# A change to a kernel

A Trainium2 kernel in raw Bass. Each change is traced through the code before it is run; then its result is given, and at the end why.

## The inputs

From the reference program:

~~~python
D_MODEL = 1024
BATCH = 1
SEQ = 512
DEPTH = 1
RWKV_WIDTH = 512
HEAD_DIM = 64
N_HEADS = RWKV_WIDTH // HEAD_DIM
CONV_WIDTH = D_MODEL - RWKV_WIDTH
CONV_KERNEL = 31
CONV_PAD = CONV_KERNEL // 2
DECAY_LORA = 64
ICLR_LORA = 64
GATE_LORA = 160
N_DIR = 2
D_FF = 2816
LN_EPS = 1e-5
GN_EPS = 64e-5
NORM_EPS = 1e-12
DEEPNORM_ALPHA = (2.0 * DEPTH) ** 0.25
DEEPNORM_BETA = (8.0 * DEPTH) ** -0.25
SHIFT_COLS = 3 * RWKV_WIDTH + N_DIR * DECAY_LORA + N_DIR * ICLR_LORA + GATE_LORA
IN_COLS = SHIFT_COLS + 2 * CONV_WIDTH
RWKV_SPLITS = (RWKV_WIDTH, 2 * RWKV_WIDTH, 3 * RWKV_WIDTH,
               3 * RWKV_WIDTH + N_DIR * DECAY_LORA,
               3 * RWKV_WIDTH + N_DIR * DECAY_LORA + N_DIR * ICLR_LORA)
kernel_name = "hybrid_rwkv7_conformer_conv_deepnorm_encoder"
~~~

The reference program's inputs, by name, type and shape:

~~~text
x: float32 [1, 512, 1024]
ffn1_w_in: float32 [1, 1024, 5632]
ffn1_w_out: float32 [1, 2816, 1024]
w_in: float32 [1, 1024, 2976]
mu_prev: float32 [1, 1952]
mu_next: float32 [1, 1952]
w0: float32 [1, 2, 512]
w2: float32 [1, 2, 64, 512]
a0: float32 [1, 2, 512]
a2: float32 [1, 2, 64, 512]
g2: float32 [1, 160, 512]
k_k: float32 [1, 512]
k_a: float32 [1, 512]
r_k: float32 [1, 8, 64]
lnx_g: float32 [1, 512]
lnx_b: float32 [1, 512]
conv_dw: float32 [1, 31, 512]
conv_b: float32 [1, 512]
conv_ln_g: float32 [1, 512]
conv_ln_b: float32 [1, 512]
w_out: float32 [1, 1024, 1024]
ffn2_w_in: float32 [1, 1024, 5632]
ffn2_w_out: float32 [1, 2816, 1024]
ln1_g: float32 [1, 1024]
ln1_b: float32 [1, 1024]
ln2_g: float32 [1, 1024]
ln2_b: float32 [1, 1024]
ln3_g: float32 [1, 1024]
ln3_b: float32 [1, 1024]
~~~

## The kernel

This version passes the check below. Parts that the changes do not touch are left out, as marked.

~~~python
from contextlib import ExitStack
import math
import concourse.bass as bass
from concourse import mybir
F32 = mybir.dt.float32
F32R = mybir.dt.float32r
U8 = mybir.dt.uint8
ALU = mybir.AluOpType
ACT = mybir.ActivationFunctionType
P = 128
SEQ = 512
D_MODEL = 1024
D_FF = 2816
# ... lines 14 to 17 left out
KT = D_MODEL // P
FT = D_FF // P
JT = WIDTH // P
CHUNK = 128
NC = SEQ // CHUNK
MID = CHUNK // 2 - 1
LEVELS = 7
ALPHA = 2.0 ** 0.25
LN_EPS = 1e-5
# ... lines 27 to 36 stand in the diff
MIX_OUT = PROJ_IN + len(PROJ)
FFN2_IN = MIX_OUT + KT
FFN2_OUT = FFN2_IN + 2 * FT
N_ITEMS = FFN2_OUT + FT
# ... lines 41 to 52 left out
def encoder_block(nc, x_t, weights, params, lora, gate_tail, ident_c, head_ones_c, tri_c, level_c, out_t):
    spill = nc.dram_tensor("x1_spill", (P, KT * SEQ), F32, kind="Internal").ap()
    with ExitStack() as ctx:
# ... lines 56 to 63 left out
        head_ones = sb("head_ones", P)
# ... lines 65 to 77 left out
        x_hi = at("x_hi", 24576, KT * SEQ, F32R)
        x_lo = at("x_lo", 40960, KT * SEQ, F32R)
# ... lines 80 to 93 left out
        kk_t = at("kk_t", 73728, JT * SEQ)
# ... lines 95 to 99 left out
        wag_t = at("wag_t", 164352, 4 * SEQ)
        lora_s = at("lora_s", 172544, 4 * 512)
        tmp = at("tmp", 180736, 10 * SEQ)
# ... lines 103 to 113 left out
        state = at("state", 164352, 8 * P)
# ... lines 115 to 126 left out
        ps = [ctx.enter_context(nc.psum_tensor(f"bank{i}", [P, 512], F32)) for i in range(8)]
        def ch(t, j, n=1):
            return t[:, j * SEQ:(j + n) * SEQ]
# ... lines 130 to 135 left out
        hi_ready = sem("hi_ready")
        lo_ready = sem("lo_ready")
        weights_used = sem("weights_used")
        pairs_free = sem("pairs_free")
# ... lines 140 to 144 left out
        x_low = sem("x_low")
# ... lines 146 to 157 left out
        diag_set = sem("diag_set")
# ... lines 159 to 162 left out
        proj_free = [sem(f"proj_free{b}") for b in range(PROJ_BANKS)]
# ... lines 164 to 166 left out
        tile_done = sem("tile_done")
# ... lines 168 to 170 left out
        kk_in, kk_sq, kk_ss, kk_norm, kk_ready = (sem(n) for n in ("kk_in", "kk_sq", "kk_ss", "kk_norm", "kk_ready"))
        act_in, lora_mm, lora_act, gate_mm, gate_out = (
            sem(n) for n in ("act_in", "lora_mm", "lora_act", "gate_mm", "gate_out"))
        cum_ready, exp_ready, exp_used, mult_ready, prep_done, fac_in, fac_ready = (
            sem(n) for n in ("cum_ready", "exp_ready", "exp_used", "mult_ready", "prep_done", "fac_in", "fac_ready"))
# ... lines 176 to 188 left out
        stored = sem("stored")
        block = ctx.enter_context(nc.Block())
        turns = [(n, half) for n in range(NC) for half in range(2)]
        schedule = [("product", 0, p) for p in range(8)] + [("operand", 0, d) for d in range(2)]
# ... lines 193 to 201 stand in the diff
                        [("conv_root", 2), ("head_sum", 0), ("head_sum", 1)], [("conv_root", 3)],
                        [("head_var", 0), ("head_var", 1), ("conv_norm",)]]
                for before, stage in zip([[f] for f in fill[:7]] + side, stages):
                    schedule += before + [stage]
            elif i == len(turns):
                schedule += [("w", i - 1), ("conv_swish",), ("u", i - 1), ("conv_high",), ("mix_weights", 0),
                             ("head_root", 0)] + fill[3:7]
# ... lines 209 to 225 left out
        def nothing(*which):
            pass
        def e_buf(i):
            return ch(tmp, (3, 8)[i % 2])
# ... lines 230 to 237 left out
        def _(sp):
# ... lines 239 to 244 left out
            sp.dma_start(head_ones[:, :], head_ones_c).then_inc(consts_loaded, 16)
            sp.dma_start(tri[:, :], tri_c).then_inc(consts_loaded, 16)
            sp.dma_start(level_f[:, :], level_c).then_inc(consts_loaded, 16)
            with sp.Fori(1, N_ITEMS // 2) as t:
                for s in range(2):
                    g = t * 2
                    sp.wait_ge(hi_ready, g + (s - 1))
                    sp.wait_ge(lo_ready, g + (s - 1))
# ... lines 253 to 259 left out
        def _(pool):
# ... lines 261 to 263 left out
            pool.wait_ge(weights_used, 2 + PROJ_IN)
# ... lines 265 to 267 left out
            pool.dma_start(lora_s[:, 0:1536], lora).then_inc(lora_loaded, 16)
# ... lines 269 to 274 left out
        def _(pe):
            pe.sem_inc(weights_used, 2)
            pe.sem_inc(pairs_free, 2)
            for b in range(PROJ_BANKS):
                pe.sem_inc(proj_free[b], 1)
            def three(bank, s, k, high, low, start, stop):
                wh, wl = w_hi[s][:, k * P:(k + 1) * P], w_lo[s][:, k * P:(k + 1) * P]
# ... lines 282 to 287 stand in the diff
                for k in range(KT):
                    pe.wait_ge(x_low, KT * n_x + k + 1)
                    last = three(bank, s, k, ch(x_hi, k), ch(x_lo, k), k == 0, k == KT - 1)
                last.then_inc(weights_used, 1)
            def down_tile(g, s, f, high, low, first, last_one, order=range(KT), banks_read={}):
                pe.wait_ge(hi_ready, g + 1)
                pe.wait_ge(lo_ready, g + 1)
                for d in order:
                    if d in banks_read:
                        pe.wait_ge(*banks_read[d])
                    last = three(ps[d], s, d, high[:, bass.ds(f * SEQ, SEQ)], low[:, bass.ds(f * SEQ, SEQ)],
                                 first, last_one)
                    if last_one and d < KT - 1:
# ... lines 301 to 307 stand in the diff
                            up_tile(i * 4 + (in0 + 2 * s + part), part, ps[2 * s + part], 2 * e)
                pe.wait_ge(h_ready, FT * e + FT - 2)
                down_tile(out0, 0, 0, h_hi, h_lo, True, False, order=(4, 5, 6, 7, 0, 1, 2, 3),
                          banks_read={0: (h_ready, FT * (e + 1) - 1), 2: (h_ready, FT * (e + 1))})
                with pe.Fori(0, FT // 2 - 1) as i:
                    for s in (1, 0):
                        down_tile(i * 2 + (out0 + 2 - s), s, i * 2 + (2 - s), h_hi, h_lo, False, False)
                down_tile(out0 + FT - 1, 1, FT - 1, h_hi, h_lo, False, True)
            def layer_sums(n):
                for k in range(KT):
                    pe.wait_ge(ln_in, KT * n + k + 1)
                    last = pe.matmul(ps[0][:, :], ones[:, :], ch(y_ln, k), start=k == 0, stop=k == KT - 1)
                last.then_inc(ln_sum, 1)
                for k in range(KT):
                    pe.wait_ge(ln_squared, KT * n + k + 1)
                    last = pe.matmul(ps[1][:, :], ones[:, :], ch(sq_ln, k), start=k == 0, stop=k == KT - 1)
                last.then_inc(ln_var, 1)
            swiglu(FFN1_IN, FFN1_OUT, 0)
# ... lines 326 to 336 stand in the diff
                    pe.wait_ge(tile_done, 2)
                    pe.wait_ge(act_in, 1)
                    pe.wait_ge(kk_norm, JT)
                for d in range(2):
                    for what in range(2):
                        rows = slice(64 * d, 64 * d + 64)
                        i = 4 * j + 2 * d + what
                        if j >= 1:
                            pe.wait_ge(lora_act, i - 3)
# ... lines 346 to 377 stand in the diff
                if use:
                    pe.wait_ge(ring_free[b], use)
                return ps[b]
            def product(i, p):
# ... lines 382 to 384 left out
                bank = ring("product", i, p)
# ... lines 386 to 396 left out
            def ax_stage(i, m):
                for d in range(2):
# ... lines 399 to 405 left out
                    for u in range(4):
                        x_now = ident_r[:, :] if m == 0 else tile_of(tt_i if m == 1 else x_i, d, u)
                        last = pe.matmul(px[:, u * P:(u + 1) * P], tile_of(at_r, d, u), x_now, start=True, stop=True)
                    last.then_inc(lx_mm[d], 1)
            def xy_stage(i, m):
                for d in range(2):
# ... lines 412 to 418 left out
                    if m:
                        for u in range(4):
                            last = pe.matmul(px[:, u * P:(u + 1) * P], y_now[u], tile_of(tt_i, d, u),
                                             start=True, stop=True)
                        last.then_inc(xn_mm[d], 1)
                    for u in range(4):
                        last = pe.matmul(py[:, u * P:(u + 1) * P], tile_of(tt_i, d, u), y_now[u],
                                         start=True, stop=True)
                    last.then_inc(yn_mm[d], 1)
            def newton(i):
                n, half = turns[i]
                for d in range(2):
# ... lines 431 to 435 left out
                    for u in range(4):
                        last = pe.matmul(px[:, u * P:(u + 1) * P], prod(half, d, u, "qb"),
                                         tile_of(x_i, d, u).bitcast(F32), start=False, stop=True,
                                         skip_group_check=True)
                    last.then_inc(nw_mm[d], 1)
            def inverse(i):
                for d in range(2):
# ... lines 443 to 445 left out
                    for u in range(4):
                        last = pe.matmul(py[:, u * P:(u + 1) * P], tile_of(e_i, d, u),
                                         tile_of(y_i, d, u).bitcast(F32), start=True, stop=True)
                    last.then_inc(in_mm[d], 1)
            def tokens(i):
# ... lines 451 to 453 left out
                for k, t in enumerate((b_m, k_m)):
                    bank = ring("tokens", i, k=k)
                    for d in range(2):
                        for jj in range(2):
                            t0 = (d * JT + 2 * half + jj) * SEQ + chunk(n, d) * CHUNK
                            last = pe.transpose(bank[:, (2 * d + jj) * P:(2 * d + jj + 1) * P],
                                                t[:, t0:t0 + CHUNK], ident[:, :])
                    last.then_inc(tok_mm, 1)
# ... lines 462 to 476 left out
            def run_w(i):
# ... lines 478 to 485 left out
                for d, jj in pairs:
# ... lines 487 to 489 left out
                    for u in (2 * jj, 2 * jj + 1):
                        last = pe.matmul(ps[6][:, head_at(d, u)], prod(half, d, u, "qk"), v_of(i, d, u),
                                         start=n == 0, stop=True, skip_group_check=True)
                last.then_inc(w_mm, 1)
            def run_u(i):
# ... lines 495 to 498 left out
                for d in range(2):
                    for u in range(4):
                        c0 = unit(half, d, u) * P
                        last = pe.matmul(ps[6][:, head_at(d, u)], inv[:, c0:c0 + P], w_c[:, head_at(d, u)],
                                         start=True, stop=True)
                last.then_inc(u_mm, 1)
            def run_y(i, p):
# ... lines 506 to 514 left out
                for u in (2 * jj, 2 * jj + 1):
# ... lines 516 to 518 left out
                    last = pe.matmul(o, v_of(i, d, u), prod(half, d, u, "rk"), start=False, stop=True,
                                     skip_group_check=True)
                if p == len(pairs) - 1:
                    last.then_inc(y_mm, 1)
            def run_state(i):
# ... lines 524 to 528 left out
                for d, jj in pairs:
                    o, t = ps[7][:, pair_at(d, jj)], pair_at(d, jj)
                    pe.matmul(o, b_tok[:, t], u_c[:, t], start=True, stop=False)
                    last = pe.matmul(o, k_tok[:, t], v_of(i, d, 2 * jj, 2), start=False, stop=True)
                last.then_inc(s_mm, 1)
            def conv_sum():
                bank = ring("conv_sum")
                for j in range(JT):
                    pe.wait_ge(conv_done, j + 1)
                    last = pe.matmul(bank[:, :], ones[:, :], ch(conv_t, j), start=j == 0, stop=j == JT - 1)
                last.then_inc(cn_sum, 1)
            def conv_var():
                bank = ring("conv_var")
                for j in range(JT):
                    pe.wait_ge(cn_sq, j + 1)
                    last = pe.matmul(bank[:, :], ones[:, :], ch(cn_t, j), start=j == 0, stop=j == JT - 1)
                last.then_inc(cn_var, 1)
            def gate(j):
                bank = ring("gate", j)
                pe.matmul(bank[:, :], lora_s[:, 1024 + j * P:1024 + (j + 1) * P], ch(wag_t, 2), start=True, stop=False)
                pe.matmul(bank[:, :], lora_s[0:32, 1536 + j * P:1536 + (j + 1) * P], wag_t[0:32, 3 * SEQ:4 * SEQ],
                          start=False, stop=True).then_inc(gate_mm, 1)
            def head_sum(j):
                bank = ring("head_sum", j)
                pe.wait_ge(y_out, 2 * (len(turns) - 1 + j // 2))
                pe.matmul(bank[:, :], head_ones[:, :], ch(y_t, j), start=True, stop=True).then_inc(gn_sum, 1)
            def head_var(j):
# ... lines 556 to 562 stand in the diff
                     "head_sum": head_sum, "head_var": head_var, "head_root": nothing, "nothing": nothing}
            for what, *which in schedule:
                steps[what](*which)
            pe.wait_ge(inv_ready[0], len(turns))
# ... lines 567 to 580 left out
        def _(act):
            def high(g, s, turn):
                act.wait_ge(raw_landed[s], turn * 16 + 16)
                act.wait_ge(weights_used, g + 1)
                act.activation(w_hi[s][:, :], raw[s][:, :], ACT.Copy).then_inc(hi_ready, 1)
            def swiglu(in0, out0, e, last):
                with act.Fori(0, FT // 2) as i:
                    for s in range(2):
                        g = i * 4 + (in0 + 2 * s)
                        high(g + 2, 0, i * 2 + (in0 // 2 + s + 1))
                        act.wait_ge(weights_used, g + 3)
                        act.wait_ge(pairs_free, i * 2 + (s + 1 + FT * e))
                        act.activation(ch(sig, s), ps[2 * s][:, :], ACT.Sigmoid).then_inc(sig_ready, 1)
# ... lines 594 to 597 left out
            def norm(n):
                for k in range(KT):
                    act.wait_ge(ln_centered, KT * n + k + 1)
                    act.activation(ch(sq_ln, k), ch(y_ln, k), ACT.Square).then_inc(ln_squared, 1)
# ... lines 602 to 604 left out
                for k in range(KT):
# ... lines 606 to 608 left out
                    if n < 2:
                        act.activation(ch(x_hi, k), ch(y_ln, k), ACT.Identity, **gain).then_inc(x_high, 1)
            high(0, 0, 0)
            for k in range(KT):
                act.wait_ge(x_loaded[k // 2], 16)
                act.activation(ch(x_hi, k), ch(x32, k), ACT.Copy).then_inc(x_high, 1)
            high(1, 1, 0)
            act.wait_ge(consts_loaded, 80)
# ... lines 617 to 639 stand in the diff
                        .then_inc(lora_act, 1)
                    act.wait_ge(lora_mm, 4 * j + 2 * d + 2)
                    act.activation(ch(tmp, 5 * d + 1), ps[5 + 2 * d][:, :], ACT.Sigmoid, bias=col("a0", d * JT + j))\
                        .then_inc(lora_act, 1)
                    act.wait_ge(lora_act, 4 * j + 2 * d + 2)
                    act.activation(ch(tmp, 5 * d + 2), ch(tmp, 5 * d + 1), ACT.Identity, scale=col("k_a", j),
                                   bias=own[:, 16 + j:17 + j]).then_inc(mult_ready, 1)
            def decays(j):
                act.wait_ge(cum_ready, 2 * j + 2)
                for d in range(2):
                    past, before = ch(tmp, 5 * d + 4), ch(tmp, 5 * d)
                    sources = [(past, 1), (before, -1), (past, -1)] if d == 0 else \
                              [(before, -1), (past, 1), (before, 1)]
                    for w, (src, sign) in enumerate(sources):
                        i = 6 * j + 3 * d + w
# ... lines 655 to 664 stand in the diff
                g = PROJ_IN + q
                high(g + 2, q % 2, (g + 2) // 2) if g + 2 < MIX_OUT else None
                act.wait_ge(weights_used, g + 3)
                bank = ps[q % PROJ_BANKS]
                if what == "conv_gate":
                    act.activation(u_t[:, j * ULEN + PAD:j * ULEN + PAD + SEQ], bank[:, :], ACT.Sigmoid)\
                        .then_inc(proj_free[q % PROJ_BANKS], 1)
                elif what != "conv_value":
                    if what == "k" and j == 0:
                        act.wait_ge(spilled, 16)
                    dst = {"wd": (wag_t, 0), "ad": (wag_t, 1), "gd": (wag_t, 2 + j), "k": (k_t, j), "r": (r_t, j),
# ... lines 676 to 687 stand in the diff
            def xy_stage(i, m):
                for d in range(2):
                    if m:
                        act.wait_ge(xn_mm[d], i * (LEVELS - 1) + m)
# ... lines 692 to 694 left out
            def newton(i):
# ... lines 696 to 721 left out
            def conv_sum():
                for j in range(JT):
                    act.wait_ge(cn_cent, j + 1)
                    act.activation(ch(cn_t, j), ch(conv_t, j), ACT.Square).then_inc(cn_sq, 1)
# ... lines 726 to 732 left out
            def conv_norm():
# ... lines 734 to 737 left out
                for j in range(JT):
                    act.wait_ge(cn_z, j + 1)
                    act.activation(ch(cn_t, j), ch(conv_t, j), ACT.Sigmoid).then_inc(cn_sig, 1)
            def conv_high():
                for j in range(JT):
                    act.wait_ge(conv_out, j + 1)
                    act.activation(ch(x_hi, JT + j), ch(conv_t, j), ACT.Copy).then_inc(mix_high, 1)
# ... lines 745 to 754 left out
            def head_sum(j):
                act.wait_ge(gn_cent, j + 1)
                act.activation(ch(gn_sq_t, j), ch(y_t, j), ACT.Square).then_inc(gn_sq, 1)
            def head_var(j):
                b = ring_use[("head_var", j, 0)][0]
                act.wait_ge(gn_var, j + 1)
                act.activation(ch(gn_std_t, j), ps[b][:, :], ACT.Sqrt, scale=1.0 / HEAD, bias=eps[3][:, :])\
# ... lines 762 to 768 stand in the diff
                     "gate": gate, "head_sum": head_sum, "head_var": head_var, "head_root": nothing,
                     "nothing": nothing}
            for what, *which in schedule:
                steps[what](*which)
            for k in range(KT):
                if k < JT:
                    act.wait_ge(gn_norm, k + 1)
                    act.activation(ch(y_t, k), ch(y_t, k), ACT.Identity, scale=col("lnx_g", k), bias=col("lnx_b", k))\
# ... lines 777 to 779 left out
                if k < JT:
                    act.wait_ge(mix_in, k + 1)
                    act.activation(ch(x_hi, k), ch(y_t, k), ACT.Copy).then_inc(mix_high, 1)
# ... lines 783 to 786 left out
        def _(dve):
            own_steps = [0]
            def step(ins):
                own_steps[0] += 1
                ins.then_inc(vec, 1)
                dve.wait_ge(vec, own_steps[0])
            def low(g, s):
                dve.wait_ge(hi_ready, g + 1)
                dve.tensor_tensor(w_lo[s][:, :], raw[s][:, :], w_hi[s][:, :].bitcast(F32), ALU.subtract)\
                    .then_inc(lo_ready, 1)
            def swiglu(in0, out0, e, last):
                with dve.Fori(0, FT // 2) as i:
                    for s in range(2):
# ... lines 800 to 803 left out
                        dve.tensor_tensor(ch(h_raw, s), ps[2 * s][:, :], ch(sig, s), ALU.mult).then_inc(gated, 1)
                        low(g + 3, 1)
                        dve.wait_ge(weights_used, g + 4)
                        dve.wait_ge(gated, pair + 1)
                        dve.tensor_tensor(ch(h_raw, s), ps[2 * s + 1][:, :], ch(h_raw, s), ALU.mult)\
                            .then_inc(pairs_free, 1)
                        dve.wait_ge(pairs_free, pair + 3)
                        f = bass.ds(i * (2 * SEQ) + s * SEQ, SEQ)
                        dve.tensor_copy(h_hi[:, f], ch(h_raw, s)).then_inc(h_high, 1)
# ... lines 813 to 827 stand in the diff
                        .then_inc(ln_centered, 1)
                dve.wait_ge(ln_std, n + 1)
                dve.reciprocal(rstd[:, :], std[:, :]).then_inc(ln_rstd, 1)
                dve.wait_ge(ln_rstd, n + 1)
                for k in range(KT + 2):
                    if k < KT:
                        dve.tensor_tensor(ch(y_ln, k), ch(y_ln, k), rstd[:, :], ALU.mult).then_inc(ln_norm, 1)
                    if n < 2 and k >= 2:
                        dve.wait_ge(x_high, KT * (n + 1) + k - 1)
                        dve.tensor_tensor(ch(x_lo, k - 2), ch(x32, k - 2), ch(x_hi, k - 2).bitcast(F32), ALU.subtract)\
                            .then_inc(x_low, 1)
# ... lines 839 to 843 left out
            for k in range(KT):
                dve.wait_ge(x_high, k + 1)
                dve.tensor_tensor(ch(x_lo, k), ch(x32, k), ch(x_hi, k).bitcast(F32), ALU.subtract).then_inc(x_low, 1)
# ... lines 847 to 849 left out
            dve.tensor_copy(ident_r[:, :], ident[:, :]).then_inc(diag_set, 1)
            dve.tensor_scalar(two_r[:, :], ident[:, :], 2.0, None, ALU.mult).then_inc(diag_set, 1)
            dve.tensor_scalar(minus_r[:, :], ident[:, :], -1.0, None, ALU.mult).then_inc(diag_set, 1)
            p0, n0 = PAR["mu_prev"], PAR["mu_next"]
            step(dve.tensor_tensor(own[:, 0:16], par[:, p0:p0 + 16], par[:, n0:n0 + 16], ALU.add))
            dve.tensor_scalar(own[:, 0:16], own[:, 0:16], -1.0, 1.0, ALU.mult, ALU.add).then_inc(own_set, 1)
# ... lines 856 to 860 left out
            def tap(j, k):
                window = u_t[:, j * ULEN + k:j * ULEN + k + SEQ]
                weight = par[:, PAR["conv_dw"] + k * JT + j:PAR["conv_dw"] + k * JT + j + 1]
                if k == 0:
                    step(dve.tensor_scalar(ch(conv_t, j), window, weight, col("conv_b", j), ALU.mult, ALU.add))
                elif k < TAPS - 1:
                    step(dve.scalar_tensor_tensor(ch(conv_t, j), window, weight, ch(conv_t, j), ALU.mult, ALU.add))
# ... lines 868 to 881 stand in the diff
                    dve.wait_ge(mult_ready, 2 * j + d + 1)
                    step(dve.tensor_tensor_scan(cum, h_reset[:, :], rate, 0.0, ALU.mult, ALU.add))
                    step(dve.tensor_tensor(p_view, c_view, c_view[:, :, MID:MID + 1].to_broadcast([P, NC, CHUNK]),
                                           ALU.subtract))
                    f0 = (d * JT + j) * (NC - 1)
                    dve.tensor_tensor(fac[:, f0:f0 + NC - 1].rearrange("p (c a) -> p c a", a=1),
                                      p_view[:, 0:NC - 1, CHUNK - 1:CHUNK], c_view[:, 1:NC, MID:MID + 1],
                                      ALU.add).then_inc(fac_in, 1)
# ... lines 890 to 897 stand in the diff
                    i = 6 * j + 3 * d
                    dve.wait_ge(exp_ready, i + 1)
                    dve.tensor_tensor(b_m[:, slot:slot + SEQ], a, e_buf(i), ALU.mult)
                    dve.tensor_tensor(k_m[:, slot:slot + SEQ], kd, e_buf(i), ALU.mult).then_inc(exp_used, 1)
                    dve.wait_ge(exp_ready, i + 2)
                    dve.scalar_tensor_tensor(q_view[:, :, 0, :], ch(kk_t, j).rearrange("p (c t) -> p c t", c=NC), -1.0,
                                             e_buf(i + 1).rearrange("p (c t) -> p c t", c=NC), ALU.mult, ALU.mult)\
                        .then_inc(exp_used, 1)
                    dve.wait_ge(exp_ready, i + 3)
                    dve.tensor_tensor(q_view[:, :, 1, :], ch(r_t, j).rearrange("p (c t) -> p c t", c=NC),
                                      e_buf(i + 2).rearrange("p (c t) -> p c t", c=NC), ALU.mult)\
                        .then_inc(exp_used, 1)
                    dve.wait_ge(exp_used, i + 3)
                    if d:
                        step(dve.tensor_tensor(ch(k_t, j), ch(tmp, 2), kd, ALU.add))
                        dve.scalar_tensor_tensor(ch(k_t, j), ch(k_t, j), col("r_k", j), ch(r_t, j),
# ... lines 914 to 923 stand in the diff
                g = PROJ_IN + q
                low(g + 2, q % 2) if g + 2 < MIX_OUT else None
                bank, free = ps[q % PROJ_BANKS], proj_free[q % PROJ_BANKS]
                if what == "conv_value":
                    dve.wait_ge(weights_used, g + 3)
                    dve.wait_ge(proj_free[(q - 1) % PROJ_BANKS], 2 + q // PROJ_BANKS)
# ... lines 930 to 932 left out
                    dve.sem_inc(tile_done, 1)
                elif what != "conv_gate":
# ... lines 935 to 940 left out
                    step(dve.scalar_tensor_tensor(later, bank[:, 0:SEQ - 1], col("mu_prev", m), later,
                                                  ALU.mult, ALU.add))
                    step(dve.scalar_tensor_tensor(earlier, bank[:, 1:SEQ], col("mu_next", m), earlier,
                                                  ALU.mult, ALU.add))
                    dve.sem_inc(free, 1)
# ... lines 946 to 954 stand in the diff
                n, half = turns[i]
                d, u = divmod(p, 4)
                b = ring_use[("product", i, p, 0)][0]
# ... lines 958 to 965 left out
            def operand(i, d):
# ... lines 967 to 976 left out
            def ax_stage(i, m):
                for d in range(2):
                    dve.wait_ge(lx_mm[d], i * LEVELS + m + 1)
                    l0 = (d * LEVELS + m) * P
                    dve.tensor_tensor(tt_i[:, d * 512:(d + 1) * 512].rearrange("p (u s) -> p u s", u=4),
                                      ps[2 + d][:, :].rearrange("p (u s) -> p u s", u=4),
                                      level[:, l0:l0 + P].rearrange("p (a s) -> p a s", a=1).to_broadcast([P, 4, P]),
                                      ALU.mult).then_inc(t_ready[d], 1)
            def xy_stage(i, m):
                some_taps((3, 3, 3, 2, 0, 1, 2)[m])
            def newton(i):
# ... lines 988 to 990 left out
            def run_y(i, p):
# ... lines 992 to 995 left out
                for d in range(2):
                    dst = y_t[:, 2 * half * SEQ:(2 * half + 2) * SEQ].rearrange("p (j c t) -> p j c t", j=2, c=NC)[
                        :, :, chunk(n, d), :]
                    src = ps[7][:, 2 * d * CHUNK:(2 * d + 2) * CHUNK].rearrange("p (j t) -> p j t", j=2)
                    if n < NC // 2:
                        dve.tensor_copy(dst, src).then_inc(y_out, 1)
                    else:
                        dve.tensor_tensor(dst, src, dst, ALU.add).then_inc(y_out, 1)
            def run_state(i):
# ... lines 1005 to 1014 left out
                for d in range(2):
                    for jj in range(2):
                        f = (d * JT + 2 * half + jj) * (NC - 1) + (n if d == 0 else NC - 2 - n)
                        c0 = (2 * d + jj) * P
                        dve.scalar_tensor_tensor(now[:, c0:c0 + P], s_new[:, c0:c0 + P], fac[:, f:f + 1],
                                                 head_ones[:, :], ALU.mult, ALU.mult).then_inc(s_out, 1)
            def conv_sum():
                b = ring_use[("conv_sum", 0)][0]
                dve.wait_ge(cn_sum, 1)
                for j in range(JT):
                    dve.scalar_tensor_tensor(ch(conv_t, j), ps[b][:, :], -1.0 / WIDTH, ch(conv_t, j),
                                             ALU.mult, ALU.add).then_inc(cn_cent, 1)
                dve.wait_ge(cn_cent, JT)
                dve.sem_inc(ring_free[b], 1)
            def conv_root(p):
                if p == 0:
                    dve.wait_ge(cn_root, 1)
                part = slice(p * P, (p + 1) * P)
                step(dve.reciprocal(ch(cn_std, 1)[:, part], ch(cn_std, 0)[:, part]))
            def conv_norm():
                for j in range(JT):
                    dve.tensor_tensor(ch(conv_t, j), ch(conv_t, j), ch(cn_std, 1), ALU.mult).then_inc(cn_norm, 1)
            def conv_swish():
                for j in range(JT):
                    dve.wait_ge(cn_sig, j + 1)
                    dve.tensor_tensor(ch(conv_t, j), ch(conv_t, j), ch(cn_t, j), ALU.mult).then_inc(conv_out, 1)
# ... lines 1041 to 1047 left out
            def head_sum(j):
                b = ring_use[("head_sum", j, 0)][0]
                dve.wait_ge(gn_sum, j + 1)
                dve.scalar_tensor_tensor(ch(y_t, j), ps[b][:, :], -1.0 / HEAD, ch(y_t, j), ALU.mult, ALU.add)\
                    .then_inc(gn_cent, 1)
                dve.wait_ge(gn_cent, j + 1)
                dve.sem_inc(ring_free[b], 1)
            def head_root(j):
# ... lines 1056 to 1062 stand in the diff
                     "gate": nothing, "head_sum": head_sum, "head_var": nothing, "head_root": head_root,
                     "nothing": nothing}
            for what, *which in schedule:
                steps[what](*which)
            for k in range(KT):
                if k < JT - 1:
                    head_root(k + 1)
                if k < JT:
# ... lines 1071 to 1077 stand in the diff
                        .then_inc(mix_low, 1)
            dve.wait_ge(reloaded, 16)
            norm(1, FFN2_IN, x_back, ALPHA)
            swiglu(FFN2_IN, FFN2_OUT, 1, 1)
            norm(2, N_ITEMS, x32, 2 * ALPHA)
def kernel(**inputs):
# ... lines 1084 to 1121 left out
    lora = np.ascontiguousarray(np.concatenate(
# ... lines 1123 to 1125 left out
    src, dst = np.arange(CHUNK)[:, None], np.arange(CHUNK)[None, :]
# ... lines 1127 to 1149 left out
~~~

## The check

Each version is built for the chip and then run in the instruction-level simulator with its race detector on. The run must end, and the outputs must be finite and agree with the reference within bounds. A version can fail by a data race, a semaphore race, a deadlock, NaN or inf, wrong values, a read of memory that it has not written, or a refusal by the build. The simulator fills memory that was never written with NaN and refuses most reads of bytes that still belong to an earlier tile.

## Change 1, to the kernel above

~~~diff
--- before.py
+++ after.py
@@ -27,10 +27,12 @@
 GN_EPS = 64e-5
 NORM_EPS = 1e-12
 KAPPA = math.exp(-0.5)
-PROJ = [("wd", 0), ("ad", 0), ("gd", 0), ("gd", 1)]
-PROJ += [("k", j) for j in range(JT)] + [("r", j) for j in range(JT)] + [("v", j) for j in range(JT)]
+PROJ = [("wd", 0), ("ad", 0)] + [("k", j) for j in range(JT)] + [("gd", 0), ("gd", 1)]
+PROJ += [("r", j) for j in range(JT)] + [("v", j) for j in range(JT)]
 PROJ += [(w, j) for j in range(JT) for w in ("conv_gate", "conv_value")]
 PROJ_BANKS = 4
+FIRST_K = PROJ.index(("k", 0))
+RATES_AT = (10, 13, 16, 20)
 FFN1_IN = 0
 FFN1_OUT = FFN1_IN + 2 * FT
 PROJ_IN = FFN1_OUT + FT
@@ -193,9 +195,9 @@
         for i in range(len(turns) + 1):
             stages = [(what, i, m) for m in range(LEVELS) for what in ("ax", "xy")] + [("newton", i), ("inverse", i)]
             fill = [("w", i - 1), ("u", i - 1), ("tokens", i - 1)] + [("y", i - 1, p) for p in range(4)] \
-                if i else [("nothing",)] * 7
+                if i else [("values", j) for j in range(JT)] + [("bonus", j) for j in range(JT - 1)]
             ahead = [("product", i + 1, p) for p in range(8)] if i + 1 < len(turns) else [("nothing",)] * 8
-            fill += ahead[:2] + [("state", i - 1) if i else ("nothing",)] + ahead[2:]
+            fill += ahead[:2] + [("state", i - 1) if i else ("bonus", JT - 1)] + ahead[2:]
             if i == len(turns) - 1:
                 side = [[("conv_sum",)], [("gate", 0)], [("conv_var",)], [("gate", 1)],
                         [("gate", 2), ("conv_root", 0)], [("gate", 3), ("conv_root", 1)],
@@ -282,6 +284,15 @@
                 pe.matmul(bank[:, :], wh, high, start=start, stop=False)
                 pe.matmul(bank[:, :], wh, low, start=False, stop=False)
                 return pe.matmul(bank[:, :], wl, high, start=False, stop=stop)
+            def up_pair(g, bank0, bank1, n_x):
+                pe.wait_ge(hi_ready, g + 2)
+                pe.wait_ge(lo_ready, g + 2)
+                for k in range(KT):
+                    pe.wait_ge(x_low, KT * n_x + k + 1)
+                    for s, bank in enumerate((bank0, bank1)):
+                        last = three(bank, s, k, ch(x_hi, k), ch(x_lo, k), k == 0, k == KT - 1)
+                        if k == KT - 1:
+                            last.then_inc(weights_used, 1)
             def up_tile(g, s, bank, n_x):
                 pe.wait_ge(hi_ready, g + 1)
                 pe.wait_ge(lo_ready, g + 1)
@@ -301,7 +312,12 @@
                         last.then_inc(sums_done, 1)
                 last.then_inc(weights_used, 1)
             def swiglu(in0, out0, e):
-                with pe.Fori(0, FT // 2) as i:
+                pe.wait_ge(pairs_free, FT * e + 1)
+                up_pair(in0, ps[0], ps[1], 2 * e)
+                pe.wait_ge(pairs_free, FT * e + 2)
+                for part in range(2):
+                    up_tile(in0 + 2 + part, part, ps[2 + part], 2 * e)
+                with pe.Fori(1, FT // 2) as i:
                     for s in range(2):
                         pe.wait_ge(pairs_free, i * 2 + (s + 1 + FT * e))
                         for part in range(2):
@@ -326,11 +342,9 @@
             pe.wait_ge(ones_set, 1)
             pe.wait_ge(consts_loaded, 80)
             layer_sums(0)
-            def kk_sums():
-                for j in range(JT):
-                    pe.wait_ge(kk_sq, j + 1)
-                    pe.matmul(ps[4 + j][:, :], head_ones[:, :], ch(tmp, j), start=True, stop=True)\
-                        .then_inc(kk_ss, 1)
+            def kk_sums(j):
+                pe.wait_ge(kk_sq, j + 1)
+                pe.matmul(ps[4 + j][:, :], head_ones[:, :], ch(tmp, j), start=True, stop=True).then_inc(kk_ss, 1)
             def lora(j):
                 if j == 0:
                     pe.wait_ge(lora_loaded, 32)
@@ -346,32 +360,36 @@
                         pe.matmul(ps[4 + i % 4][:, :], lora_s[rows, 512 * what + j * P:512 * what + (j + 1) * P],
                                   wag_t[rows, what * SEQ:(what + 1) * SEQ], start=True, stop=True)\
                             .then_inc(lora_mm, 1)
-            between = {9: [kk_sums], 11: [lambda: lora(0)], 13: [lambda: lora(1)], 15: [lambda: lora(2)],
-                       17: [lambda: lora(3)]}
-            for q in range(len(PROJ)):
+            pe.wait_ge(proj_free[0], 1)
+            pe.wait_ge(proj_free[1], 1)
+            up_pair(PROJ_IN, ps[0], ps[1], 1)
+            for q in range(2, len(PROJ)):
                 b = q % PROJ_BANKS
                 pe.wait_ge(proj_free[b], q // PROJ_BANKS + 1)
                 up_tile(PROJ_IN + q, q % 2, ps[b], 1)
-                for more in between.get(q, []):
-                    more()
-            pe.wait_ge(lora_act, 16)
-            pe.wait_ge(tile_done, 16)
-            for j in range(JT):
+                if 0 <= q - FIRST_K - 2 < JT:
+                    kk_sums(q - FIRST_K - 2)
+                if q + 1 in RATES_AT:
+                    lora(RATES_AT.index(q + 1))
+            pe.wait_ge(prep_done, 2 * JT)
+            pe.wait_ge(diag_set, 3)
+            for b in range(PROJ_BANKS):
+                pe.wait_ge(proj_free[b], len(PROJ) // PROJ_BANKS + 1)
+            def values(j):
+                if j == 0:
+                    pe.wait_ge(lora_act, 4 * 4)
+                    pe.wait_ge(tile_done, 16)
                 if j >= 2:
                     pe.wait_ge(vtok_out, j - 1)
                 for c in range(NC):
                     last = pe.transpose(ps[6 + j % 2][:, c * P:(c + 1) * P],
                                         v_t[:, j * SEQ + c * CHUNK:j * SEQ + (c + 1) * CHUNK], ident[:, :])
                 last.then_inc(vtok_mm, 1)
-            for j in range(JT):
+            def bonus(j):
                 pe.wait_ge(vtok_out, j + 3) if j < 2 else pe.wait_ge(bonus_out, j - 1)
                 pe.wait_ge(bonus_in, j + 1)
                 pe.matmul(ps[6 + j % 2][:, :], head_ones[:, :], ch(k_t, j), start=True, stop=True)\
                     .then_inc(bonus_mm, 1)
-            pe.wait_ge(prep_done, 2 * JT)
-            pe.wait_ge(diag_set, 3)
-            for b in range(PROJ_BANKS):
-                pe.wait_ge(proj_free[b], len(PROJ) // PROJ_BANKS + 1)
             head_rows = [slice(0, 64), slice(64, 128)]
             def ring(*step, k=0):
                 b, use = ring_use[(*step, k)]
@@ -556,7 +574,7 @@
                 bank = ring("head_var", j)
                 pe.wait_ge(gn_sq, j + 1)
                 pe.matmul(bank[:, :], head_ones[:, :], ch(gn_sq_t, j), start=True, stop=True).then_inc(gn_var, 1)
-            steps = {"product": product, "operand": nothing, "ax": ax_stage, "xy": xy_stage, "newton": newton,
+            steps = {"values": values, "bonus": bonus, "product": product, "operand": nothing, "ax": ax_stage, "xy": xy_stage, "newton": newton,
                      "inverse": inverse, "tokens": tokens, "w": run_w, "u": run_u, "y": run_y, "state": run_state,
                      "conv_sum": conv_sum, "conv_var": conv_var, "conv_root": nothing, "conv_norm": nothing, "conv_swish": nothing,
                      "conv_high": nothing, "conv_low": nothing, "mix_weights": nothing, "gate": gate,
@@ -617,23 +635,22 @@
             act.wait_ge(eps_set, 4)
             swiglu(FFN1_IN, FFN1_OUT, 0, 0)
             norm(0)
-            def wag_functions():
-                act.wait_ge(tile_done, 4)
+            def decay_tanh():
+                act.wait_ge(tile_done, 1)
                 act.activation(ch(wag_t, 0), ch(wag_t, 0), ACT.Tanh).then_inc(act_in, 1)
-                act.activation(ch(wag_t, 2, 2), ch(wag_t, 2, 2), ACT.Sigmoid).then_inc(act_in, 1)
-            def kk_squares():
-                for j in range(JT):
-                    act.wait_ge(kk_in, j + 1)
-                    act.activation(ch(tmp, j), ch(kk_t, j), ACT.Square).then_inc(kk_sq, 1)
-            def kk_roots():
-                for j in range(JT):
-                    act.wait_ge(kk_ss, j + 1)
-                    act.activation(ch(tmp, j), ps[4 + j][:, :], ACT.Sqrt).then_inc(kk_norm, 1)
+            def kk_square(j):
+                act.wait_ge(kk_in, j + 1)
+                act.activation(ch(tmp, j), ch(kk_t, j), ACT.Square).then_inc(kk_sq, 1)
+            def kk_root(j):
+                act.wait_ge(kk_ss, j + 1)
+                act.activation(ch(tmp, j), ps[4 + j][:, :], ACT.Sqrt).then_inc(kk_norm, 1)
             def rates(j):
                 if j:
                     act.wait_ge(prep_done, 2 * j)
                 else:
-                    act.wait_ge(kk_ready, 1)
+                    act.wait_ge(kk_ready, JT)
+                    act.wait_ge(tile_done, 2 + JT + 2)
+                    act.activation(ch(wag_t, 2, 2), ch(wag_t, 2, 2), ACT.Sigmoid).then_inc(act_in, 1)
                 for d in range(2):
                     act.wait_ge(lora_mm, 4 * j + 2 * d + 1)
                     act.activation(ch(tmp, 5 * d), ps[4 + 2 * d][:, :], ACT.Sigmoid, bias=col("w0", d * JT + j))\
@@ -655,10 +672,6 @@
                         if i >= 2:
                             act.wait_ge(exp_used, i - 1)
                         act.activation(e_buf(i), src, ACT.Exp, scale=sign * KAPPA).then_inc(exp_ready, 1)
-            between = {4: [wag_functions], 8: [kk_squares], 10: [kk_roots]}
-            for j in range(JT):
-                between[12 + 2 * j] = [lambda j=j: rates(j)]
-                between[13 + 2 * j] = [lambda j=j: decays(j)]
             act.wait_ge(own_set, 2)
             parts = 0
             for q, (what, j) in enumerate(PROJ):
@@ -676,12 +689,21 @@
                            "v": (v_t, j)}[what]
                     m = MU[what, j]
                     act.activation(ch(*dst), bank[:, :], ACT.Identity, scale=own[:, m:m + 1]).then_inc(proj_part, 1)
-                for more in between.get(q, []):
-                    more()
+                if q == 1:
+                    decay_tanh()
+                if 0 <= q - FIRST_K - 1 < JT:
+                    kk_square(q - FIRST_K - 1)
+                if 0 <= q - FIRST_K - 3 < JT:
+                    kk_root(q - FIRST_K - 3)
+                if q in RATES_AT:
+                    rates(RATES_AT.index(q))
+                if q - 1 in RATES_AT:
+                    decays(RATES_AT.index(q - 1))
             act.wait_ge(fac_in, 2 * JT)
             act.activation(fac[:, :], fac[:, :], ACT.Exp, scale=-KAPPA).then_inc(fac_ready, 1)
-            act.wait_ge(prep_done, 2 * JT)
-            for j in range(JT):
+            def values(j):
+                if j == 0:
+                    act.wait_ge(prep_done, 2 * JT)
                 act.wait_ge(vtok_mm, j + 1)
                 act.activation(v_tok[:, :].rearrange("p (c w) -> p c w", c=NC)[:, :, j * P:(j + 1) * P],
                                ps[6 + j % 2][:, :].rearrange("p (c w) -> p c w", c=NC), ACT.Copy).then_inc(vtok_out, 1)
@@ -762,7 +784,7 @@
                     .then_inc(gn_std, 1)
                 act.wait_ge(gn_std, j + 1)
                 act.sem_inc(ring_free[b], 1)
-            steps = {"product": nothing, "operand": nothing, "ax": nothing, "xy": xy_stage, "newton": newton,
+            steps = {"values": values, "bonus": nothing, "product": nothing, "operand": nothing, "ax": nothing, "xy": xy_stage, "newton": newton,
                      "inverse": inverse, "tokens": tokens, "w": run_w, "u": run_u, "y": nothing, "state": nothing,
                      "conv_sum": conv_sum, "conv_var": conv_var, "conv_root": nothing, "conv_norm": conv_norm,
                      "conv_swish": nothing, "conv_high": conv_high, "conv_low": nothing, "mix_weights": mix_weights,
@@ -813,15 +835,19 @@
                         dve.wait_ge(h_high, pair + 1)
                         dve.tensor_tensor(h_lo[:, f], ch(h_raw, s), h_hi[:, f].bitcast(F32), ALU.subtract)\
                             .then_inc(h_ready, 1)
-                with dve.Fori(0, FT // 2 - last) as i:
+                with dve.Fori(0, FT // 2 - 1) as i:
                     for s in range(2):
                         low(i * 2 + (out0 + 2 + s), s)
+                if not last:
+                    low(out0 + FT, 0)
             def norm(n, items_done, x, residual):
                 for k in range(KT):
                     dve.wait_ge(sums_done, (KT - 1) * n + k + 1) if k < KT - 1 else \
                         dve.wait_ge(weights_used, 2 + items_done)
                     dve.scalar_tensor_tensor(ch(y_ln, k), ch(x, k), residual, ps[k][:, :], ALU.mult, ALU.add)\
                         .then_inc(ln_in, 1)
+                if n < 2:
+                    low(items_done + 1, 1)
                 dve.wait_ge(ln_sum, n + 1)
                 for k in range(KT):
                     dve.scalar_tensor_tensor(ch(y_ln, k), ps[0][:, :], -1.0 / D_MODEL, ch(y_ln, k), ALU.mult, ALU.add)\
@@ -868,14 +894,15 @@
                 else:
                     dve.scalar_tensor_tensor(ch(conv_t, j), window, weight, ch(conv_t, j), ALU.mult, ALU.add)\
                         .then_inc(conv_done, 1)
-            def kk_normalized():
-                dve.wait_ge(kk_norm, JT)
-                step(dve.tensor_scalar(ch(tmp, 0, 4), ch(tmp, 0, 4), NORM_EPS, None, ALU.max))
-                step(dve.reciprocal(ch(tmp, 0, 4), ch(tmp, 0, 4)))
-                dve.tensor_tensor(kk_t[:, :], kk_t[:, :], ch(tmp, 0, 4), ALU.mult).then_inc(kk_ready, 1)
-                dve.wait_ge(kk_ready, 1)
-            def sums(j):
-                for d in range(2):
+            def kk_normalized(j):
+                dve.wait_ge(kk_norm, j + 1)
+                step(dve.tensor_scalar(ch(tmp, j), ch(tmp, j), NORM_EPS, None, ALU.max))
+                step(dve.reciprocal(ch(tmp, j), ch(tmp, j)))
+                dve.tensor_tensor(ch(kk_t, j), ch(kk_t, j), ch(tmp, j), ALU.mult).then_inc(kk_ready, 1)
+            def sums(j, directions):
+                for d in directions:
+                    if j == 0 and d == 0:
+                        dve.wait_ge(kk_ready, JT)
                     rate, a, kd, cum, past = (ch(tmp, 5 * d + i) for i in range(5))
                     c_view = cum.rearrange("p (c t) -> p c t", c=NC)
                     p_view = past.rearrange("p (c t) -> p c t", c=NC)
@@ -890,8 +917,8 @@
                     dve.tensor_tensor(rate, past, rate, ALU.subtract).then_inc(cum_ready, 1)
                     step(dve.tensor_tensor(kd, kd, ch(k_t, j), ALU.mult))
                     step(dve.tensor_tensor(a, a, ch(kk_t, j), ALU.mult))
-            def operands(j):
-                for d in range(2):
+            def operands(j, directions):
+                for d in directions:
                     a, kd = ch(tmp, 5 * d + 1), ch(tmp, 5 * d + 2)
                     slot = (d * JT + j) * SEQ
                     q_view = qr[:, 2 * slot:2 * slot + 2 * SEQ].rearrange("p (c w t) -> p c w t", c=NC, w=2)
@@ -914,10 +941,12 @@
                                                  ALU.mult, ALU.mult).then_inc(bonus_in, 1)
                         dve.wait_ge(bonus_in, j + 1)
                     dve.sem_inc(prep_done, 1)
-            between = {11: [kk_normalized]}
-            for j in range(JT):
-                between[12 + 2 * j] = [lambda j=j: sums(j)]
-                between[13 + 2 * j] = [lambda j=j: operands(j)]
+            between = {FIRST_K + 4 + j: [(kk_normalized, j)] for j in range(JT)}
+            for j, q in enumerate(RATES_AT):
+                end = (RATES_AT + (len(PROJ),))[j + 1]
+                for at_q, part in ((q, (sums, j, (0,))), (q + 1, (sums, j, (1,))), (q + 2, (operands, j, (0,))),
+                                   (min(q + 3, end - 1), (operands, j, (1,)))):
+                    between.setdefault(at_q, []).append(part)
             parts = 0
             dve.wait_ge(pads_set, 2 * JT)
             for q, (what, j) in enumerate(PROJ):
@@ -946,9 +975,9 @@
                     dve.sem_inc(tile_done, 1)
                     if what == "k":
                         dve.tensor_scalar(ch(kk_t, j), ch(k_t, j), col("k_k", j), None, ALU.mult).then_inc(kk_in, 1)
-                for more in between.get(q, []):
-                    more()
-            for j in range(JT):
+                for part, *which in between.get(q, []):
+                    part(*which)
+            def bonus(j):
                 dve.wait_ge(bonus_mm, j + 1)
                 dve.tensor_tensor(ch(v_t, j), ps[6 + j % 2][:, :], ch(v_t, j), ALU.mult).then_inc(bonus_out, 1)
             def product(i, p):
@@ -1056,7 +1085,7 @@
                 dve.wait_ge(gn_std, j + 1)
                 step(dve.reciprocal(ch(gn_std_t, j), ch(gn_std_t, j)))
                 dve.tensor_tensor(ch(y_t, j), ch(y_t, j), ch(gn_std_t, j), ALU.mult).then_inc(gn_norm, 1)
-            steps = {"product": product, "operand": operand, "ax": ax_stage, "xy": xy_stage, "newton": newton,
+            steps = {"values": nothing, "bonus": bonus, "product": product, "operand": operand, "ax": ax_stage, "xy": xy_stage, "newton": newton,
                      "inverse": inverse, "tokens": nothing, "w": nothing, "u": nothing, "y": run_y, "state": run_state,
                      "conv_sum": conv_sum, "conv_var": nothing, "conv_root": conv_root, "conv_norm": conv_norm,
                      "conv_swish": conv_swish, "conv_high": nothing, "conv_low": conv_low, "mix_weights": mix_weights,
@@ -1071,7 +1100,7 @@
                     dve.wait_ge(gn_z, k + 1)
                     step(dve.tensor_tensor(ch(y_t, k), ch(y_t, k), ch(v_t, k), ALU.add))
                     dve.tensor_tensor(ch(y_t, k), ch(y_t, k), ch(gate_t, k), ALU.mult).then_inc(mix_in, 1)
-                low(MIX_OUT + 2 + k, k % 2)
+                low(MIX_OUT + 2 + k, k % 2) if k < KT - 1 else None
                 if k < JT:
                     dve.wait_ge(mix_high, JT + k + 1)
                     dve.tensor_tensor(ch(x_lo, k), ch(y_t, k), ch(x_hi, k).bitcast(F32), ALU.subtract)\
~~~

### Trace

1. Hunks in order.
 - PROJ is reordered; FIRST_K and RATES_AT = (10, 13, 16, 20) are added.
 - The first pass of `fill` gets `values` and `bonus` steps (PSUM banks 6 and 7).
 - `up_pair` is added on the PE, and `swiglu` peels its first trip (ps[0..3], `pairs_free`, `weights_used`).
 - PE `kk_sums(j)` is split per j, `lora(j)` moves to q + 1 in RATES_AT, and `values`/`bonus` become steps.
 - ACT: `decay_tanh`, `kk_square`, `kk_root`, the gate sigmoid inside `rates(0)`, new q positions for `rates` and `decays`, and `values` as a step.
 - DVE: the last `low` calls move into `norm`; `kk_normalized(j)`, `sums(j, directions)` and `operands(j, directions)` get new positions; `bonus` becomes a step; the mix loop drops its last `low`.

2. The PROJ order is wd 0, ad 1, k 2 to 5, gd 6 and 7, r 8 to 11, v 12 to 15, conv 16 to 23. The length stays 24. FIRST_K = 2. The host packing of the weights lies in left-out lines.

3. Does `up_pair` starve? At FFN1 it needs `hi_ready` 2 and `lo_ready` 2. ACT prints `high(0, 0, 0)` and `high(1, 1, 0)`, neither needing a PE tile beyond the initial `pe.sem_inc(weights_used, 2)`. The DVE's first calls for these items are left out. The two accumulation groups alternate between ps[0] and ps[1], which are separate banks, so the zero region of one does not touch the other, as the Trainium skill's PSUM page states. `pairs_free` 1 and 2 for e = 0, and 23 and 24 for e = 1, equal the loop's old i = 0 values.

4. Is each `low` still called once? FFN1_OUT = 44 and PROJ_IN = 66. The new loop gives items 46 to 65, `low(out0 + FT, 0)` gives 66, and `low(items_done + 1, 1)` gives 67 if items_done is 66; that first `norm` call is left out. At the second norm, MIX_OUT = 90 and FFN2_IN = 98: the mix loop covers 92 to 98, and the norm covers 99. The slots alternate correctly. The move comes after the wait `2 + items_done`, so the last down tile has already released its slot. This closes.

5. kk chain, j = 0: DVE makes `kk_in` at q = 2; ACT squares at q = 3; PE sums after tile 4; ACT roots at q = 5; DVE normalizes at q = 6. For j = 3 these are q = 5, 6, 7, 8 and 9. Each stage sits at a later q than its source. `rates(0)` at q = 10 waits for `kk_ready` JT, so tmp 0 to 3 are not overwritten before their last reader. `lora(0)` after PE tile 9 waits for `kk_norm` JT before writing banks 4 to 7. The gate sigmoid waits for `tile_done` 8, which covers tiles 0 to 7. All of this is ordered.

6. Placement of the rate pieces for j = 0. ACT: `if q in RATES_AT: rates(...)` puts `rates(0)` at q = 10; `if q - 1 in RATES_AT` puts `decays(0)` at the end of q = 11. DVE: `(q, (sums, j, (0,)))`, `(q + 1, (sums, j, (1,)))`, `(q + 2, (operands, j, (0,)))`, and `min(q + 3, end - 1)` with end = 13. So `sums` run at q = 10 and 11, and both `operands` at the end of q = 12.

7. Can `decays(0)` finish at ACT q = 11? It first waits for `cum_ready` 2, which DVE's `sums` at q = 10 and 11 supply. DVE tile 11 needs ACT's activation of tile 11, which precedes `decays(0)`, so that wait is met. The loop then runs i = 0 and 1 without a use wait. At i = 2 the lines are `if i >= 2: act.wait_ge(exp_used, i - 1)`, so ACT waits for `exp_used` 1.

8. Who increments `exp_used`? The printed increments are in `operands`: the first is on `k_m[...]` after `dve.wait_ge(exp_ready, i + 1)`. For j = 0 that instruction is on the DVE queue at the end of q = 12. No preset of `exp_used` is printed, and the wait `i - 1` fits two buffers of `e_buf` starting from zero.

9. Can DVE reach the end of q = 12 while ACT is held in q = 11? The q = 12 body opens with `low(g + 2, q % 2) if g + 2 < MIX_OUT else None`. With g = 66 + 12 = 78 this is `low(80, 0)`, whose first line is `dve.wait_ge(hi_ready, g + 1)`, that is `hi_ready` ≥ 81. ACT raises `hi_ready` to 81 only in `high(80, ...)`, the first call of its own q = 12 trip. At ACT q = 11 the highest item converted is 77 + 2 = 79, giving `hi_ready` = 80.

10. The cycle is therefore: ACT in `decays(0)` (q = 11) waits for `exp_used` 1; DVE must run `operands(0, (0,))` for that; DVE stands before it at `hi_ready` 81; ACT issues that increment only after `decays(0)`. The Trainium skill's ScalarE and VectorE queues are strict FIFO, as its PSUM page states, so neither engine can step past its wait. The tile itself adds a second hold: PROJ[12] is ("v", 0), and its ACT activation is also queued after `decays(0)`.

11. Does the unchanged version contain the same hold? There `between[13 + 2 * j]` placed `decays` on ACT and `operands` on DVE at the same q, so at q = 13 ACT had already issued `high` and the activation before `decays`, and DVE could reach `operands`. The new order puts `operands` one tile later than `decays`, which opens the cycle. For j = 1, 2 and 3 the pairs are ACT q = 14, 17, 21 against DVE 15, 18, 22. The first two repeat the cycle; at 22 `low` is skipped because g + 2 = 90, which changes nothing for j = 0.

12. Do the PE or PSUM steps fail sooner? `lora(1)` after PE tile 12 waits for `lora_act` 1 to 4, supplied by `rates(0)`. PE then continues only as far as the stalled `hi_ready` or `proj_free` allow. `values` and `bonus` lie after all of this and are never reached; `values(0)` would wait for `lora_act` 16 and `tile_done` 16.

13. Weighing: the hold in steps 7 to 10 does not depend on timing. ACT always meets `exp_used` 1 before it issues the `hi_ready` increment that DVE needs. The earlier steps show no race or unwritten read on the printed lines. The expected outcome is a hang in the projection phase, near tile 12.

Verdict before the run: it deadlocks (chance of passing: 4 in 100).

### Result

The version deadlocked.

~~~text
DeadlockException: Deadlock detected!
simulate(): machine quiescent with 12 timeline(s) still parked — deadlock:
  Core 0: DVE waits for ACT, ACT waits for DVE.
  The program has branches, so an instruction said to be still to come may never run.
  Core 0: DVE is stuck at I-6391 (TensorTensor, kernel.py:817): hi_ready (Sem108) is 80 and must be >= 81. ACT I-5064 (Activation, kernel.py:603) would add 1, but comes 5 instructions after I-5055, where ACT is stuck; 25 more instructions would add to it.
  Core 0: ACT is stuck at I-5055 (Activation, kernel.py:674): exp_used (Sem165) is 0 and must be >= 1. DVE I-6401 (TensorTensor, kernel.py:928) would add 1, but comes 6 instructions after I-6391, where DVE is stuck; 23 more instructions would add to it.
  Core 0: PE is stuck at I-1158 (EventSemaphore, just before kernel.py:284): hi_ready (Sem108) is 80 and mus
~~~

## Trying a fix

Steps 8 to 10 found this: `exp_used` 1 comes from `operands(0, (0,))`, behind `hi_ready` 81. Moving every `decays` one tile later, `decays(0)` to 12, alone fails later: `decays(2)`, then at 18, also needs `exp_used` 16 from `operands(2, (1,))` at 19. Splitting `decays` by direction, as the DVE does, supplies both.

~~~diff
--- before.py
+++ after.py
@@ -662,7 +662,7 @@
                     act.activation(ch(tmp, 5 * d + 2), ch(tmp, 5 * d + 1), ACT.Identity, scale=col("k_a", j),
                                    bias=own[:, 16 + j:17 + j]).then_inc(mult_ready, 1)
-            def decays(j):
+            def decays(j, directions):
                 act.wait_ge(cum_ready, 2 * j + 2)
-                for d in range(2):
+                for d in directions:
                     past, before = ch(tmp, 5 * d + 4), ch(tmp, 5 * d)
                     sources = [(past, 1), (before, -1), (past, -1)] if d == 0 else \
@@ -698,6 +698,10 @@
                 if q in RATES_AT:
                     rates(RATES_AT.index(q))
-                if q - 1 in RATES_AT:
-                    decays(RATES_AT.index(q - 1))
+                for r, first in enumerate(RATES_AT):
+                    end = (RATES_AT + (len(PROJ),))[r + 1]
+                    if q == first + 2:
+                        decays(r, (0,))
+                    if q == min(first + 3, end - 1):
+                        decays(r, (1,))
             act.wait_ge(fac_in, 2 * JT)
             act.activation(fac[:, :], fac[:, :], ACT.Exp, scale=-KAPPA).then_inc(fac_ready, 1)
~~~

ACT now runs the two directions at q = 12 and 12, 15 and 15, 18 and 19, 22 and 23, exactly where DVE runs `operands`. Each trip's `high` and activation precede its exponentials, so DVE can reach their reader. Counts and buffer order stay unchanged. The remaining risk is a fault that this hang hid, most likely in the first scan pass, where `values` and `bonus` meet left-out waits and buffer placements. Chance of passing: 85 in 100.

The patched version passed the check.

The run confirms the split: all four `decays` groups end, so `exp_used` and `hi_ready` no longer block each other. It was not run on a chip. The fault is cured, and the new order of the tiles and of the DVE's pieces stays. "Each trip's `high` and activation" is too wide: `high` is skipped at q = 22 and 23, and `conv_value` at 19 and 23 has no ACT activation. The feared hidden fault did not appear.

## Why change 1 failed

An in-order engine may wait on another's result only at a trip where it has already issued what the other must pass first. The code and the message give the two queues, and the Trainium skill's PSUM page their strict FIFO order. Before the change `between[13 + 2 * j]` kept `decays` and `operands` at one q on both engines. The cycle holds on every schedule, so a chip would hang too (not run).

The trace in hindsight. The forecast was right, by the true cause. Steps 7 to 10 decided it and hold. The message also settles step 8's inference that nothing presets `exp_used`.

Step 11 is incomplete: it stops at q = 22 for j = 3. There `operands(3, (0,))` brings `exp_used` to 21, but the last exponential, i = 23, needs 22, from q = 23. DVE's `conv_value` there waits for `proj_free[2]` 7, which ACT raises at q = 22, after `decays(3)`. So j = 3 would also hang (not run). The patched version covers it by running the second direction at q = 23.

Steps 2 and 4 left the weight packing and the first `norm` call to unprinted lines; the patched version's pass bears both out.

To carry over. When work is rescheduled per loop trip on two in-order engines, check that an engine's waits on the other's results come after everything of its own that the other must pass first to give them, counting the shared per-trip waits such as `hi_ready`.
